# A change to a kernel

A Trainium2 kernel in Tile. Each change is traced through the code before it is run; then its result is given, and at the end why.

## The inputs

From the reference program:

~~~python
D_MODEL = 2048
BATCH = 1
SEQ = 256
DEPTH = 2
N_MIXERS = 2
BLOCK = 128
NEG_INF = -1e30
RMS_EPS = 1e-6
FOX_HEAD_DIM = 64
FOX_HEADS = D_MODEL // FOX_HEAD_DIM
FOX_WIDTH = FOX_HEADS * FOX_HEAD_DIM
FOX_IN = 4 * FOX_WIDTH + FOX_HEADS
SWA_HEAD_DIM = 64
SWA_Q_HEADS = D_MODEL // SWA_HEAD_DIM
SWA_KV_HEADS = SWA_Q_HEADS // 8
SWA_GROUP = SWA_Q_HEADS // SWA_KV_HEADS
SWA_WINDOW = 128
SWA_WIDTH = SWA_Q_HEADS * SWA_HEAD_DIM
SWA_KV_WIDTH = SWA_KV_HEADS * SWA_HEAD_DIM
SWA_IN = 2 * SWA_WIDTH + 2 * SWA_KV_WIDTH
ROPE_THETA = 500000.0
ROT_DIM = SWA_HEAD_DIM // 4
N_FOX_LAYERS = (DEPTH + 1) // 2
N_SWA_LAYERS = DEPTH // 2
kernel_name = "fox_swa_sink_interleaved_gated_hybrid"
_drawn_inputs = setup_inputs
def setup_inputs(seed: int = 0) -> dict:
    key = jax.random.key(seed)
    ks = jax.random.split(key, 10)
    x = jax.random.normal(ks[0], (BATCH, SEQ, D_MODEL), jnp.float32)
    norm_g = 1.0 + 0.02 * jax.random.normal(ks[1], (DEPTH, D_MODEL), jnp.float32)
    fox_w_in = jax.random.normal(ks[2], (N_FOX_LAYERS, D_MODEL, FOX_IN), jnp.float32) * D_MODEL ** -0.5
    fox_b_f = (jnp.linspace(1.0, 6.0, FOX_HEADS, dtype=jnp.float32)[None, :]
               + 0.1 * jax.random.normal(ks[3], (N_FOX_LAYERS, FOX_HEADS), jnp.float32))
    fox_w_out = jax.random.normal(ks[4], (N_FOX_LAYERS, FOX_WIDTH, D_MODEL), jnp.float32) * FOX_WIDTH ** -0.5
    swa_w_in = jax.random.normal(ks[5], (N_SWA_LAYERS, D_MODEL, SWA_IN), jnp.float32) * D_MODEL ** -0.5
    swa_sinks = 0.5 * jax.random.normal(ks[6], (N_SWA_LAYERS, SWA_Q_HEADS), jnp.float32)
    swa_w_out = jax.random.normal(ks[7], (N_SWA_LAYERS, SWA_WIDTH, D_MODEL), jnp.float32) * SWA_WIDTH ** -0.5
    final_g = 1.0 + 0.02 * jax.random.normal(ks[8], (D_MODEL,), jnp.float32)
    return {"x": x, "norm_g": norm_g, "fox_w_in": fox_w_in, "fox_b_f": fox_b_f,
            "fox_w_out": fox_w_out, "swa_w_in": swa_w_in, "swa_sinks": swa_sinks,
            "swa_w_out": swa_w_out, "final_g": final_g}
def setup_inputs(seed=0):
    import zlib
    import numpy as np
    out = dict(_drawn_inputs(seed))
    spreads = {}
    factors = {'norm_g': 6.62, 'swa_sinks': 60.662, 'final_g': 8.166}
    for name, (base, spread) in spreads.items():
        noise = np.random.default_rng([zlib.crc32(name.encode()), seed]).standard_normal(out[name].shape)
        drawn = base * np.exp(spread * noise) if base else spread * noise
        out[name] = __import__('jax').numpy.asarray(drawn.astype(out[name].dtype))
    for name, factor in factors.items():
        out[name] = (out[name] * factor).astype(out[name].dtype)
    return out
~~~

## The kernel

This version passes the check below.

~~~python
from contextlib import ExitStack
import numpy as np
import concourse.bass as bass
import concourse.tile as tile
from concourse import mybir
from concourse.masks import make_identity
from concourse._compat import with_exitstack
F32 = mybir.dt.float32
F32R = mybir.dt.float32r
AF = mybir.ActivationFunctionType
ALU = mybir.AluOpType
AX = mybir.AxisListType
P = 128
S = 256
D = 2048
KT = D // P
H = 32
HD = 64
KVH = 4
ROT = 16
EPS = 1e-6
HP = 200
WARM = 9
V_PARTS = (1, 1, 2, 3, 3, 3, 3)
QK_PARTS = (1, 1, 2, 4, 4, 4)
NORM0 = 82
ROWS0 = 10
FORGET = 6
FORGOT = 20
BIAS = 14
SCALE_DUE = 8
FOX_DUE = ((16, 34, 80), (32, 58, 106))
FOX_FIRST = ((46, 66, 90), (62, 82, 106))
FOX_LAST = ((14, 32, 80), (34, 72, 86))
SWA_DUE = ((16, 40, 52), (44, 64, 74))
SWA_LAST = ((26, 45, 56), (30, 56, 68))
WBUFS = 5
LOOK = WBUFS - 2
NEG = -1e30
LOWEST = -3.4e38
SCALE = HD ** -0.5
@with_exitstack
def trunk(
    ctx: ExitStack,
    tc: tile.TileContext,
    xt_d: bass.AP,
    xtok_d: bass.AP,
    g_d: bass.AP,
    bf_d: bass.AP,
    vf_d: bass.AP,
    fox_in_d: bass.AP,
    fox_out_d: bass.AP,
    swa_in_d: bass.AP,
    swa_out_d: bass.AP,
    sink_d: bass.AP,
    rope_d: bass.AP,
    tail_g_d: bass.AP,
    out_d: bass.AP,
    tail_d: bass.AP,
):
    nc = tc.nc
    def mm(*args, **kw):
        tc.keep_in_program_order(nc.tensor.matmul(*args, **kw))
    def transpose(out, in_, ident):
        tc.keep_in_program_order(nc.tensor.transpose(out, in_, ident))
    cpool = ctx.enter_context(tc.tile_pool(name="const", bufs=1))
    g_sb = cpool.tile([P, 3, KT], F32, name="g_sb")
    nc.scalar.dma_start(out=g_sb, in_=g_d)
    big = ctx.enter_context(tc.tile_pool(name="big", bufs=1))
    wpool = ctx.enter_context(tc.tile_pool(name="weights", bufs=WBUFS))
    work = ctx.enter_context(tc.tile_pool(name="work", bufs=2))
    dram = ctx.enter_context(tc.tile_pool(name="dram", bufs=1, space=bass.MemoryType.DRAM))
    ps_acc = ctx.enter_context(tc.tile_pool(name="ps_acc", bufs=4, space=bass.MemoryType.PSUM))
    ps_s = ctx.enter_context(tc.tile_pool(name="ps_s", bufs=2, space=bass.MemoryType.PSUM))
    ps_t = ctx.enter_context(tc.tile_pool(name="ps_t", bufs=1, space=bass.MemoryType.PSUM))
    ps_y = ctx.enter_context(tc.tile_pool(name="ps_y", bufs=1, space=bass.MemoryType.PSUM))
    xs = big.tile([P, KT, 2, S], F32R, name="xs")
    ys = big.tile([P, KT, 2, S], F32R, name="ys")
    xT = big.tile([P, KT, S], F32, name="xT")
    nc.scalar.dma_start(out=xT[:, 1:2, :], in_=xt_d[:, 1:2, :])
    nc.scalar.preload_act_table_set("natural_log_exp_and_others")
    clock = [0]
    due = {}
    def after(steps, fn):
        due.setdefault(clock[0] + max(steps, 1), []).append(fn)
    def tick():
        clock[0] += 1
        for fn in due.pop(clock[0], ()):
            with tc.high_priority(HP):
                fn()
    bf_sb = cpool.tile([H, 1], F32, name="bf_sb")
    nc.gpsimd.dma_start(out=bf_sb, in_=bf_d)
    ones = cpool.tile([P, P], F32, name="ones")
    nc.vector.memset(ones, 1.0)
    warm = ps_s.tile([P, 512], F32, tag="S", name="warm")
    for _ in range(WARM):
        mm(warm[:, 0:P], ones, ones, start=True, stop=True)
    def fill_where_not(ap, pattern, base, mult):
        nc.gpsimd.affine_select(
            out=ap, in_=ap, compare_op=ALU.is_ge, fill=NEG, base=base,
            pattern=pattern, channel_multiplier=mult,
        )
    def inv_rms(sums, name, columns):
        ps = ps_s.tile([P, 512], F32, tag="S", name=f"ps_{name}")
        for i, a in enumerate(sums):
            mm(ps[:, 0:S], ones, a, start=i == 0, stop=i == len(sums) - 1)
        n = S
        if columns:
            n = S + 2
            for th in range(2):
                for i, a in enumerate(sums):
                    mm(
                        ps[:, S + th : S + th + 1], a[:, th * P : (th + 1) * P], ones[:, 0:1],
                        start=i == 0, stop=i == len(sums) - 1,
                    )
        v = cpool.tile([P, S + 2], F32, tag="rms_v", name=f"v_{name}")[:, 0:n]
        nc.vector.tensor_scalar(v, ps[:, 0:n], 1.0 / D, EPS, op0=ALU.mult, op1=ALU.add)
        r = cpool.tile([P, S + 2], F32, tag="rms_r", name=f"r_{name}", bufs=2)[:, 0:n]
        nc.scalar.activation(r, v, AF.Ln)
        nc.scalar.activation(r, r, AF.Exp, scale=-0.5)
        t = cpool.tile([P, S + 2], F32, tag="rms_t", name=f"t_{name}")[:, 0:n]
        nc.vector.scalar_tensor_tensor(out=t, in0=r, scalar=-0.5, in1=r, op0=ALU.mult, op1=ALU.mult)
        nc.vector.tensor_mul(t, t, v)
        nc.vector.scalar_tensor_tensor(out=r, in0=t, scalar=1.5, in1=r, op0=ALU.add, op1=ALU.mult)
        return r
    def split_x(kt, layer):
        g = g_sb[:, layer, kt : kt + 1]
        nc.scalar.activation(xs[:, kt, 0, :], xT[:, kt, :], AF.Copy, scale=g)
        nc.vector.scalar_tensor_tensor(
            out=xs[:, kt, 1, :], in0=xT[:, kt, :], scalar=g, in1=xs[:, kt, 0, :].bitcast(F32),
            op0=ALU.mult, op1=ALU.subtract,
        )
    class Unit:
        def __init__(self, pieces, kind, consume, n=256, acts=None, halves=True, early=False, acc=None):
            self.kind, self.consume, self.n, self.halves = kind, consume, n, halves
            self.early, self.acc = early, acc or (ps_acc, "acc")
            self.acts = xs if acts is None else acts
            self.parts, kt = [], 0
            for src, sizes in pieces:
                off = 0
                for s in sizes:
                    self.parts.append((src, off, sum(sizes), kt, s))
                    off += s
                    kt += s
            assert kt == KT
            self.ps = [None, None]
    loaded = {}
    STAGES = (("row", S, 4), ("pts", 3 * P, 4), ("gt", 2 * S, 3), ("st", 6 * P, 2))
    state = {"after_norm": []}
    def load(unit, p):
        src, off, total, kt0, s = unit.parts[p]
        n = unit.n
        if off == 0:
            for tag, size, bufs in STAGES:
                if unit.early and total * n <= size:
                    raw = work.tile([P, size], F32, tag=tag, name="wraw", bufs=bufs)
                    break
            else:
                raw = wpool.tile([P, 2048], F32, tag="wraw", name="wraw", bufs=3)
            raw = raw[:, 0 : total * n].rearrange("p (k n) -> p k n", n=n)
            nc.sync.dma_start(out=raw, in_=src)
            unit.raw = raw
        raw = unit.raw[:, off : off + s, :]
        w = wpool.tile([P, 2048], F32R, tag="w", name="w")
        w = w[:, 0 : 2 * s * n].rearrange("p (k h n) -> p k h n", h=2, n=n)
        state["split"] = nc.scalar.copy(w[:, :, 0, :], raw)
        nc.vector.tensor_tensor(
            out=w[:, :, 1, :], in0=raw, in1=w[:, :, 0, :].bitcast(F32), op=ALU.subtract
        )
        loaded[unit, p] = w
    def block(unit, p, c):
        _, _, _, kt0, s = unit.parts[p]
        w, a = loaded[unit, p], unit.acts
        if p == 0:
            pool, tag = unit.acc
            unit.ps[c] = pool.tile([P, 512], F32, tag=tag, name="acc")
        n = unit.n if unit.kind == "tok" else S
        both, ps = unit.ps[c], unit.ps[c][:, 0:n]
        cs = slice(c * P, (c + 1) * P)
        def operands(i):
            kt = kt0 + i
            if unit.kind == "tok":
                return a[:, kt, 0, cs], a[:, kt, 1, cs], w[:, i]
            return w[:, i, 0, cs], w[:, i, 1, cs], a[:, kt]
        first, last = kt0 == 0, kt0 + s == KT
        ops = [operands(i) for i in range(s)]
        if unit.halves:
            for i, (sh, _, mv) in enumerate(ops):
                mm(both, sh, mv.rearrange("p h n -> p (h n)"), start=first and i == 0, stop=False)
                if i % 2:
                    tick()
            if s % 2:
                tick()
            for i, (_, sl, mv) in enumerate(ops):
                mm(ps, sl, mv[:, 0, :], start=False, stop=last and i == s - 1)
                if i % 2:
                    tick()
        else:
            for i, (sh, sl, mv) in enumerate(ops):
                mm(ps, sh, mv[:, 0, :], start=first and i == 0, stop=False)
                mm(ps, sh, mv[:, 1, :], start=False, stop=False)
                mm(ps, sl, mv[:, 0, :], start=False, stop=last and i == s - 1)
                tick()
        if p == len(unit.parts) - 1:
            unit.consume(c, unit.ps[c])
    def low_half(ps):
        s = work.tile([P, S], F32, tag="row", name="half", bufs=4)
        nc.scalar.copy(s, ps[:, S : 2 * S])
        return s
    def whole(src, kind, consume, **kw):
        return Unit([(src[q], [4, 4]) for q in range(2)], kind, consume, **kw)
    def silu(z):
        e = work.tile([P, 2, S], F32, tag="gate_e", name="gate_e", bufs=1)[:, 0 : z.shape[1], :]
        nc.scalar.activation(e, z, AF.Abs)
        nc.scalar.activation(e, e, AF.Exp, scale=-1.0)
        nc.scalar.activation(e, e, AF.Ln, bias=1.0)
        nc.vector.scalar_tensor_tensor(
            out=e, in0=z, scalar=0.0, in1=e, op0=ALU.min, op1=ALU.subtract
        )
        nc.scalar.activation(e, e, AF.Exp)
        nc.vector.tensor_mul(z, z, e)
    def gate_consumer(get_r, group, singly=False):
        def consume(c, ps):
            if c == 0:
                group.gt = work.tile([P, 2, S], F32, tag="gt", name="gt", bufs=3)
                group.gates = [None, None]
            g = group.gt[:, c, :]
            nc.vector.tensor_add(g, ps[:, 0:S], low_half(ps))
            nc.vector.tensor_mul(g, g, get_r()[:, 0:S])
            if singly:
                silu(group.gt[:, c : c + 1, :])
                group.gates[c] = g
            elif c == 1:
                silu(group.gt)
                group.gates = [group.gt[:, j, :] for j in range(2)]
        return consume
    BLK = ((slice(0, P), 0), (slice(P, 3 * P), 1))
    def biased(pss, bias, scale):
        st = work.tile([P, 2, 3 * P], F32, tag="st", name="st")
        mx = work.tile([P, 2, 2], F32, tag="mx", name="mx")
        for hh in range(2):
            for rng, qb in BLK:
                nc.vector.tensor_tensor_reduce(
                    out=st[:, hh, rng], in0=pss[hh][:, rng], in1=bias(hh, rng), scale=scale,
                    scalar=LOWEST, op0=ALU.add, op1=ALU.max, accum_out=mx[:, qb, hh : hh + 1],
                )
        return st, mx
    def exps(st, nm):
        l = work.tile([P, 2, 2], F32, tag="l", name="l")
        for hh in range(2):
            for rng, qb in BLK:
                nc.scalar.activation(
                    st[:, hh, rng], st[:, hh, rng], AF.Exp,
                    bias=nm[:, qb, hh : hh + 1], accum_out=l[:, qb, hh : hh + 1],
                )
        return l
    def normalise(st, l):
        rl = work.tile([P, 2, 2], F32, tag="rl", name="rl")
        nc.vector.reciprocal(rl, l)
        for hh in range(2):
            for rng, qb in BLK:
                nc.vector.tensor_scalar_mul(st[:, hh, rng], st[:, hh, rng], rl[:, qb, hh : hh + 1])
    TOP, BOTTOM = slice(0, HD), slice(HD, P)
    def stack_q(t):
        q2 = work.tile([P, 2, S], F32R, tag="q2", name="q2")
        for hh, (w, other) in enumerate(((TOP, BOTTOM), (BOTTOM, TOP))):
            nc.scalar.copy(q2[w, hh, :], t[w, :])
            nc.vector.tensor_sub(q2[other, hh, :], t[w, :], q2[w, hh, :].bitcast(F32))
        return q2
    def score(pss, q2, kk):
        for rng, qb in BLK:
            keys = rng.stop - rng.start
            for hh in range(2):
                q = q2[:, hh, qb * P : (qb + 1) * P]
                for part in range(2):
                    mm(
                        pss[hh][:, rng], q, kk[hh][:, part, 0:keys],
                        start=part == 0, stop=part == 1,
                    )
    class Pair:
        def __init__(self, kt, scores, v_of, gate, prepare=None):
            self.kt, self.scores, self.v_of, self.gate = kt, scores, v_of, gate
            self.prepare = prepare
            self.pts = [None, None]
        def early(self):
            self.bias = self.prepare()
        def s(self):
            self.st = self.scores()
        def t(self, hh):
            pt = ps_t.tile([P, 512], F32, tag="T", name="pt")
            for b in range(3):
                transpose(pt[:, b * P : (b + 1) * P], self.st[:, hh, b * P : (b + 1) * P], ident)
            self.pts[hh] = work.tile([P, 3 * P], F32, tag="pts", name="pts", bufs=4)
            nc.scalar.copy(self.pts[hh], pt[:, 0 : 3 * P])
        def pv(self):
            psy = ps_y.tile([P, 512], F32, tag="Y", name="psy")
            for hh in range(2):
                o = psy[hh * HD : (hh + 1) * HD, :]
                mm(o[:, 0:S], self.v_of(0, hh), self.pts[hh][:, 0:S], start=True, stop=False)
                mm(o[:, P:S], self.v_of(1, hh), self.pts[hh][:, S : 3 * P], start=False, stop=True)
            yt = work.tile([P, S], F32, tag="row", name="yt", bufs=4)
            nc.vector.tensor_mul(yt, psy[:, 0:S], self.gate())
            nc.scalar.copy(ys[:, self.kt, 0, :], yt)
            nc.vector.tensor_sub(ys[:, self.kt, 1, :], yt, ys[:, self.kt, 0, :].bitcast(F32))
        def later(self, s, t, pv):
            if self.prepare is not None:
                after(s - BIAS, self.early)
            after(s, self.s)
            after(t, lambda: self.t(0))
            after(t + 4, lambda: self.t(1))
            after(pv, self.pv)
    fox_scope = tc.tile_pool(name="fox", bufs=2)
    fox = fox_scope.__enter__()
    r0 = lambda: state["r0"]
    negc_d = dram.tile([H, 3 * P], F32, name="negc_d")
    cq = fox.tile([P, 2, H], F32, name="cq", bufs=1)
    once = fox.tile([P, 2, 3 * P], F32, tag="bc", name="once").rearrange("p a b -> p (a b)")
    ones_row, z, a = (once[0:H, i * S : (i + 1) * S] for i in range(3))
    nc.gpsimd.memset(ones_row, 1.0)
    def forget(zt):
        pt = ps_t.tile([P, 512], F32, tag="T", name="pt_z")
        for th in range(2):
            transpose(pt[0:H, th * P : (th + 1) * P], zt[:, th, :], ident)
        nc.vector.tensor_scalar_add(z, pt[0:H, 0:S], bf_sb)
        nc.scalar.activation(a, z, AF.Abs)
        nc.scalar.activation(a, a, AF.Exp, scale=-1.0)
        nc.scalar.activation(a, a, AF.Ln, bias=1.0)
        nc.vector.scalar_tensor_tensor(out=z, in0=z, scalar=0.0, in1=a, op0=ALU.min, op1=ALU.subtract)
        c = fox.tile([H, S], F32, name="c", bufs=1)
        nc.vector.tensor_tensor_scan(c, ones_row, z, 0.0, op0=ALU.mult, op1=ALU.add)
        nc.vector.tensor_scalar_mul(a, c, -1.0)
        nc.gpsimd.dma_start(out=negc_d[:, 0:P], in_=a[:, 0:P])
        nc.gpsimd.dma_start(out=negc_d[:, P : 3 * P], in_=a)
        def back():
            pt = ps_t.tile([P, 512], F32, tag="T", name="pt_c")
            for th in range(2):
                transpose(pt[:, th * H : (th + 1) * H], c[:, th * P : (th + 1) * P], ident[0:H, 0:H])
            state["forgot"] = True
            nc.vector.tensor_copy(cq, pt[:, 0 : 2 * H].rearrange("p (t h) -> p t h", t=2))
        after(FORGOT, back)
    def scaled(out, ps, scale):
        nc.scalar.activation(out, ps[:, 0:256], AF.Copy, scale=scale)
        nc.vector.scalar_tensor_tensor(
            out=out, in0=ps[:, 256:512], scalar=scale, in1=out, op0=ALU.mult, op1=ALU.add
        )
    def when_normed(fn):
        if "r0" in state:
            fn()
        else:
            state["after_norm"].append(fn)
    class FoxGroup:
        def __init__(self, g):
            self.g = g
            self.qT, self.kT = [None, None], [None, None]
        def q(self, c, ps):
            t = fox.tile([P, S], F32, tag="q", name="q", bufs=2)
            nc.vector.tensor_add(t, ps[:, 0:S], low_half(ps))
            def rest():
                nc.vector.tensor_mul(t, t, state["r08"][:, 0:S])
                self.qT[c] = stack_q(t)
            when_normed(rest)
        def k(self, c, ps):
            t = fox.tile([P, S], F32, tag="k", name="k", bufs=2)
            nc.vector.tensor_add(t, ps[:, 0:S], low_half(ps))
            when_normed(lambda: self.k_rest(c, t))
        def k_rest(self, c, t):
            nc.vector.tensor_mul(t, t, r0()[:, 0:S])
            kk = fox.tile([P, 2, 2, S], F32R, tag="kk", name="kk", bufs=2)
            for hh, (w, other) in enumerate(((TOP, BOTTOM), (BOTTOM, TOP))):
                nc.scalar.copy(kk[w, hh, 0, :], t[w, :])
                nc.scalar.copy(kk[other, hh, 0, :], t[w, :])
                high = kk[w, hh, 0, :].bitcast(F32)
                nc.vector.tensor_sub(kk[w, hh, 1, :], t[w, :], high)
                nc.vector.tensor_sub(kk[other, hh, 1, :], t[w, :], high)
            self.kT[c] = kk
            if c == 0:
                p0, p1 = self.pair(0), self.pair(1)
                for pair, d in zip((p0, p1), {0: FOX_FIRST, 7: FOX_LAST}.get(self.g, FOX_DUE)):
                    pair.later(*d)
        def v(self, c, ps):
            if c == 0:
                self.vt = fox.tile([P, 2, 256], F32, tag="vg", name="vg")
                self.vg = [None, None]
            vg = self.vg[c] = self.vt[:, c, :]
            if self.g > 0:
                scaled(vg, ps, r0()[:, S + c : S + c + 1])
                return
            if c == 0:
                state["zt"] = fox.tile([P, 2, H], F32, name="zt", bufs=1)
            zt = state["zt"][:, c, :]
            nc.scalar.copy(vg, ps[:, 0:256])
            nc.scalar.copy(zt, ps[:, 256 : 256 + H])
            def rest():
                r = r0()[:, S + c : S + c + 1]
                nc.scalar.mul(zt, zt, r)
                nc.scalar.mul(vg, vg, r)
                if c == 1:
                    after(FORGET, lambda: forget(state["zt"]))
            when_normed(rest)
        def pair(self, j):
            h0 = 4 * self.g + 2 * j
            def bias():
                assert "forgot" in state
                bc = fox.tile([P, 2, 3 * P], F32, tag="bc", name="bc")
                nc.gpsimd.dma_start(out=bc, in_=negc_d[h0 : h0 + 2, :].partition_broadcast(P))
                nc.gpsimd.tensor_add(bc, bc, fmask.unsqueeze(1).to_broadcast([P, 2, 3 * P]))
                return bc
            def scores():
                pss = [ps_s.tile([P, 512], F32, tag="S", name="ps_s") for _ in range(2)]
                kk = self.kT[j]
                score(pss, self.qT[j], (kk[:, 0], kk[:, 1]))
                bc = made.bias
                st, mx = biased(pss, lambda hh, rng: bc[:, hh, rng], 1.0)
                c2 = cq[:, :, h0 : h0 + 2]
                nc.vector.tensor_add(mx, mx, c2)
                nc.vector.tensor_sub(mx, c2, mx)
                normalise(st, exps(st, mx))
                return st
            made = Pair(
                2 * self.g + j, scores,
                lambda b, hh: self.vg[b][:, (2 * j + hh) * HD : (2 * j + hh + 1) * HD],
                lambda: self.gates[j], bias,
            )
            return made
    def cut(source, sizes):
        ends = np.cumsum(sizes).tolist()
        return [(source(b - n, b), [n]) for b, n in zip(ends, sizes)]
    units = []
    for g in range(8):
        G = FoxGroup(g)
        if g == 0:
            uv = Unit(cut(lambda a, b: vf_d[:, a:b], V_PARTS), "tok", G.v, n=256 + H, halves=False, early=True)
            uq, uk = (
                Unit(
                    cut(lambda a, b, w=fox_in_d[i, 0]: w[a // 8][:, a % 8 : a % 8 + b - a], QK_PARTS),
                    "wgt", consume, early=True, acc=acc,
                )
                for i, consume, acc in ((0, G.q, None), (1, G.k, (ps_s, "S")))
            )
            units += [uv, uq, uk, whole(fox_in_d[3, g], "wgt", gate_consumer(r0, G))]
            continue
        uq = whole(fox_in_d[0, g], "wgt", G.q)
        uk = whole(fox_in_d[1, g], "wgt", G.k)
        ug = whole(fox_in_d[3, g], "wgt", gate_consumer(r0, G))
        uv = whole(fox_in_d[2, g], "tok", G.v)
        units += [uq, uk, ug, uv]
    def out_units(src, done):
        def consumer(u):
            def consume(c, ps):
                m = 2 * u + c
                nc.vector.tensor_add(xT[:, m, :], low_half(ps), xT[:, m, :])
                nc.vector.tensor_add(xT[:, m, :], ps[:, 0:S], xT[:, m, :])
                done(m)
            return consume
        first = [
            Unit(
                [(src[u, 0], [4, 4]), (src[u, 1][:, 0:4, :], [4]), (src[u, 1][:, 4:8, :], [4])],
                "wgt", consumer(u), acts=ys,
            )
            for u in range(2)
        ]
        return first + [whole(src[u], "wgt", consumer(u), acts=ys) for u in range(2, 8)]
    def square_into(sums, m):
        s = work.tile([P, S], F32, tag="row", name="sq", bufs=4)
        nc.scalar.activation(s, xT[:, m, :], AF.Square)
        if m == 0:
            acc = cpool.tile([P, S], F32, tag="ssq", name="acc", bufs=2)
            sums.append(acc)
            nc.gpsimd.tensor_copy(acc, s)
        else:
            nc.gpsimd.tensor_add(sums[0], sums[0], s)
    sums1, sums2 = [], []
    swa = None
    def to_layer1(m):
        split_x(m, 1)
        square_into(sums1, m)
        if m == KT - 1:
            def norm():
                nonlocal swa
                fox_scope.__exit__(None, None, None)
                swa = ctx.enter_context(tc.tile_pool(name="swa", bufs=2))
                state["r1"] = r = inv_rms(sums1, "n1", True)
                rope = swa.tile([P, 2, S], F32, name="rope_c", bufs=1)
                nc.sync.dma_start(out=rope, in_=rope_d)
                nc.vector.tensor_mul(rope, rope, r[:, 0:S].unsqueeze(1).to_broadcast([P, 2, S]))
                state["rr"] = rope
                after(20, tail_residual)
            after(10, norm)
    FM = KT - 2
    tail = {}
    def tail_residual():
        pt = ps_t.tile([P, 512], F32, tag="T", name="pt_r")
        for th in range(2):
            for j in range(2):
                o = (2 * th + j) * P
                transpose(pt[:, o : o + P], xT[:, FM + j, th * P : (th + 1) * P], ident)
        tail["x"] = swa.tile([P, 2, 2 * P], F32, name="tail_x", bufs=1)
        nc.scalar.copy(tail["x"], pt.rearrange("p (t f) -> p t f", t=2))
    def to_end(m):
        square_into(sums2, m)
        nc.scalar.mul(xT[:, m, :], xT[:, m, :], g_sb[:, 2, m : m + 1])
        if m == FM - 1:
            tail["g"] = work.tile([P, 2, S], F32, tag="gate_e", name="tail_g", bufs=1)[:, 0, :]
            nc.sync.dma_start(out=tail["g"], in_=tail_g_d.partition_broadcast(P))
            def columns():
                ps = ps_s.tile([P, 512], F32, tag="S", name="ps_cols")
                for th in range(2):
                    mm(
                        ps[:, th : th + 1], sums2[0][:, th * P : (th + 1) * P], ones[:, 0:1],
                        start=True, stop=True,
                    )
                tail["ss"] = work.tile([P, 2], F32, tag="mx", name="tail_ss")
                nc.vector.tensor_scalar(
                    tail["ss"], ps[:, 0:2], 1.0 / D, EPS, op0=ALU.mult, op1=ALU.add
                )
            after(16, columns)
    def finish(th, ps):
        t = slice(th * P, (th + 1) * P)
        x = tail["x"][:, th, :]
        nc.vector.tensor_add(x, ps[:, 0 : 2 * P], x)
        sq = work.tile([P, S], F32, tag="row", name="sq_t", bufs=4)
        ss, v, r, w = (work.tile([P, 1], F32, tag=f"tail{i}", name=f"tail{i}") for i in range(4))
        nc.scalar.activation(sq, x, AF.Square, accum_out=ss)
        nc.scalar.activation(r, ss, AF.Ln, scale=1.0 / D, bias=tail["ss"][:, th : th + 1])
        nc.scalar.activation(r, r, AF.Exp, scale=-0.5)
        nc.vector.tensor_scalar(
            v, ss, 1.0 / D, tail["ss"][:, th : th + 1], op0=ALU.mult, op1=ALU.add
        )
        diag = work.tile([P, S], F32, tag="row", name="diag", bufs=4)[:, 0:P]
        nc.vector.scalar_tensor_tensor(out=w, in0=r, scalar=-0.5, in1=r, op0=ALU.mult, op1=ALU.mult)
        nc.scalar.activation(diag, ident, AF.Copy, scale=r)
        nc.vector.tensor_scalar(w, w, v, 1.5, op0=ALU.mult, op1=ALU.add)
        nc.vector.tensor_scalar_mul(diag, diag, w)
        nc.vector.tensor_mul(r, r, w)
        def scale():
            rows = ps_s.tile([P, 512], F32, tag="S", name="rows")
            mm(rows[:, 0:P], ones, diag, start=True, stop=True)
            nc.vector.scalar_tensor_tensor(
                out=x, in0=x, scalar=r, in1=tail["g"], op0=ALU.mult, op1=ALU.mult
            )
            nc.scalar.dma_start(out=tail_d[th], in_=x)
            m0 = 0
            for i, n in enumerate((2, 4, 4, 2, 2)):
                for m in range(m0, m0 + n, 2):
                    nc.vector.tensor_mul(
                        xT[:, m : m + 2, t], xT[:, m : m + 2, t],
                        rows[:, 0:P].unsqueeze(1).to_broadcast([P, 2, P]),
                    )
                eng = (nc.sync, nc.scalar)[i % 2]
                eng.dma_start(out=out_d[th, :, m0 : m0 + n, :], in_=xT[:, m0 : m0 + n, t])
                m0 += n
        if th == 0:
            after(SCALE_DUE, scale)
        else:
            scale()
    fox_units = units
    first_out = out_units(fox_out_d, to_layer1)
    r1 = lambda: state["r1"]
    hr = ROT // 2
    PARTNER = [i ^ hr if i < ROT else i for i in range(32)]
    def rotate(ps, out):
        rr = state["rr"]
        t = swa.tile([P, S], F32, tag="rot_t", name="rot_t")
        nc.vector.tensor_add(t, ps[:, 0:S], low_half(ps))
        u = swa.tile([P, S], F32, tag="rot", name="rot")
        nc.vector.stream_shuffle(u, t, PARTNER)
        nc.vector.tensor_mul(t, t, rr[:, 0, :])
        nc.vector.tensor_mul(u, u, rr[:, 1, :])
        for o, w in out:
            nc.vector.tensor_add(o, t[w, :], u[w, :])
    def swa_k(c, ps):
        if c == 0:
            state["kk"] = swa.tile([P, KVH, 2, S], F32R, name="kk", bufs=1)
        kk = state["kk"][:, 2 * c : 2 * c + 2]
        ks = swa.tile([P, 2, S], F32, name="ks", bufs=1)
        rotate(ps, [(ks[TOP, 0, :], TOP), (ks[BOTTOM, 1, :], BOTTOM)])
        nc.scalar.copy(ks[BOTTOM, 0, :], ks[TOP, 0, :])
        nc.scalar.copy(ks[TOP, 1, :], ks[BOTTOM, 1, :])
        nc.scalar.copy(kk[:, :, 0, :], ks)
        nc.vector.tensor_sub(kk[:, :, 1, :], ks, kk[:, :, 0, :].bitcast(F32))
    def swa_v(c, ps):
        if c == 0:
            state["vs"] = swa.tile([P, 2, 256], F32, name="vs", bufs=1)
        scaled(state["vs"][:, c, :], ps, r1()[:, S + c : S + c + 1])
    class SwaGroup:
        def __init__(self, u):
            self.u = u
            self.qT = [None, None]
        def q(self, c, ps):
            t = swa.tile([P, S], F32, tag="qT", name="qT")
            rotate(ps, [(t, slice(0, P))])
            self.qT[c] = stack_q(t)
            if c == 0:
                p0, p1 = self.pair(0), self.pair(1)
                for pair, d in zip((p0, p1), SWA_LAST if self.u == 7 else SWA_DUE):
                    pair.later(*d)
        def pair(self, j):
            h0 = 4 * self.u + 2 * j
            kv = self.u // 2
            def scores():
                pss = [ps_s.tile([P, 512], F32, tag="S", name="ps_s2") for _ in range(2)]
                kk = state["kk"][:, kv]
                score(pss, self.qT[j], (kk, kk))
                st, mx = biased(pss, lambda hh, rng: smask[:, rng], SCALE)
                sk = sink[:, h0 : h0 + 2].unsqueeze(1).to_broadcast([P, 2, 2])
                nc.vector.tensor_tensor(out=mx, in0=mx, in1=sk, op=ALU.max)
                nc.vector.tensor_scalar_mul(mx, mx, -1.0)
                es = work.tile([P, 2, 2], F32, tag="es", name="es")
                nc.vector.tensor_add(es, mx, sk)
                nc.scalar.activation(es, es, AF.Exp)
                l = exps(st, mx)
                nc.vector.tensor_add(l, l, es)
                normalise(st, l)
                return st
            return Pair(
                2 * self.u + j, scores,
                lambda b, hh: state["vs"][:, b, kv * HD : (kv + 1) * HD],
                lambda: self.gates[j],
            )
    swa_units = [whole(swa_in_d[8], "wgt", swa_k), whole(swa_in_d[9], "tok", swa_v)]
    for u in range(8):
        G = SwaGroup(u)
        swa_units.append(whole(swa_in_d[u], "wgt", G.q))
        swa_units.append(whole(swa_in_d[10 + u], "wgt", gate_consumer(r1, G, u == 7)))
    last_out = out_units(swa_out_d, to_end)
    last_out[7] = whole(swa_out_d[7], "tok", finish, acts=ys, halves=False)
    XP = [(0,), (1,), (2, 3), (4, 5), (6, 7), (8, 9), (10, 11), (12, 13), (14, 15)]
    XF = [3, 6, 9, 9, 12, 13, 15, 16, 19]
    def load_x(q):
        kts = XP[q]
        nc.sync.dma_start(out=xT[:, kts[0] : kts[-1] + 1, :], in_=xt_d[:, kts[0] : kts[-1] + 1, :])
    ss0 = cpool.tile([P, 2, 4], F32, name="ss0")
    def square_x(th, j):
        t = work.tile([P, 2 * S], F32, tag="gt", name="xtok", bufs=3)
        nc.sync.dma_start(out=t, in_=xtok_d[th, :, j * 512 : (j + 1) * 512])
        nc.scalar.activation(t, t, AF.Square, accum_out=ss0[:, th, j : j + 1])
    def norm0():
        v, r, w = (work.tile([P, 2], F32, tag=f"n0{i}", name=f"n0{i}", bufs=1) for i in range(3))
        nc.vector.tensor_reduce(out=v, in_=ss0, op=ALU.add, axis=AX.X)
        nc.vector.tensor_scalar(v, v, 1.0 / D, EPS, op0=ALU.mult, op1=ALU.add)
        nc.scalar.activation(r, v, AF.Ln)
        nc.scalar.activation(r, r, AF.Exp, scale=-0.5)
        nc.vector.scalar_tensor_tensor(out=w, in0=r, scalar=-0.5, in1=r, op0=ALU.mult, op1=ALU.mult)
        nc.vector.tensor_mul(w, w, v)
        rows = cpool.tile([P, S + 2], F32, tag="rms_r", name="r_n0", bufs=2)
        r1 = rows[:, S : S + 2]
        nc.vector.scalar_tensor_tensor(out=r1, in0=w, scalar=1.5, in1=r, op0=ALU.add, op1=ALU.mult)
        diag = work.tile([P, S], F32, tag="row", name="diag0", bufs=4)
        for th in range(2):
            nc.vector.tensor_scalar_mul(diag[:, th * P : (th + 1) * P], ident, r1[:, th : th + 1])
        def along_rows():
            ps = ps_t.tile([P, 512], F32, tag="T", name="ps_n0")
            mm(ps[:, 0:S], ones, diag, start=True, stop=True)
            nc.scalar.copy(rows[:, 0:S], ps[:, 0:S])
            r08 = cpool.tile([P, S], F32, name="r08")
            nc.vector.tensor_scalar_mul(r08, ps[:, 0:S], SCALE)
            state["r0"], state["r08"] = rows, r08
            for fn in state["after_norm"]:
                fn()
        after(ROWS0, along_rows)
    def in_turn(units):
        return [(u, p) for u in units for p in range(len(u.parts))]
    def out_stream(units):
        a, b = units[0:2]
        early = [(a, 0), (a, 1), (a, 2), (b, 0), (b, 1), (b, 2), (a, 3), (b, 3)]
        return early + in_turn(units[2:])
    v0, q0, k0 = fox_units[0:3]
    start = [(u, p) for p in range(3) for u in (v0, q0, k0)]
    start += [(q0, 3), (k0, 3), (v0, 3), (v0, 4), (q0, 4), (k0, 4), (v0, 5), (v0, 6), (q0, 5), (k0, 5)]
    stream = (
        start + in_turn(fox_units[3:]) + out_stream(first_out) + in_turn(swa_units) + out_stream(last_out)
    )
    fetched = [0]
    def fetch(upto):
        while fetched[0] < min(upto, len(stream)):
            load(*stream[fetched[0]])
            fetched[0] += 1
    after(NORM0, norm0)
    for q in range(len(XP)):
        if q != 1:
            load_x(q)
        for k in XP[q]:
            split_x(k, 0)
        fetch(XF[q])
    for th in range(2):
        for j in range(4):
            square_x(th, j)
    ident = cpool.tile([P, P], F32, name="ident")
    make_identity(nc, ident)
    fmask = cpool.tile([P, 3 * P], F32, name="fmask")
    nc.gpsimd.memset(fmask, 0.0)
    fill_where_not(fmask[:, 0:P], [[-1, P]], 0, 1)
    fill_where_not(fmask[:, 2 * P : 3 * P], [[-1, P]], 0, 1)
    smask = cpool.tile([P, 3 * P], F32, name="smask")
    nc.gpsimd.tensor_copy(smask, fmask)
    fill_where_not(smask[:, P : 2 * P], [[1, P]], -1, -1)
    sink = cpool.tile([P, H], F32, name="sink")
    nc.gpsimd.dma_start(out=sink, in_=sink_d.partition_broadcast(P))
    prev = None
    for i, (u, p) in enumerate(stream):
        fetch(i + 1 + LOOK)
        if u is last_out[7]:
            if p == 0:
                block(*prev, 1)
            block(u, p, 0)
            continue
        block(u, p, 0)
        if prev is not None:
            block(*prev, 1)
        prev = (u, p)
    for p in range(len(last_out[7].parts)):
        block(last_out[7], p, 1)
def _units(w, n, per):
    k, cols = w.shape
    w = w.reshape(k // P // per, per, P, cols // n, n)
    return np.ascontiguousarray(w.transpose(3, 0, 2, 1, 4))
def _rope():
    half = ROT // 2
    inv = (np.float32(500000.0) ** (-np.arange(half, dtype=np.float32) / np.float32(half))).astype(np.float32)
    ang = inv[:, None] * np.arange(S, dtype=np.float32)[None, :]
    cos, sin = np.cos(ang), np.sin(ang)
    t = np.zeros((2, 2, HD, S), np.float32)
    t[0] = 1.0
    t[0, :, :half], t[0, :, half:ROT] = cos, cos
    t[1, :, :half], t[1, :, half:ROT] = -sin, sin
    return np.ascontiguousarray(t.reshape(2, P, S).transpose(1, 0, 2))
def _layout(x, norm_g, fox_w_in, fox_b_f, fox_w_out, swa_w_in, swa_sinks, swa_w_out, final_g):
    c = np.ascontiguousarray
    x, norm_g, final_g = np.asarray(x), np.asarray(norm_g), np.asarray(final_g)
    win, wout = np.asarray(fox_w_in)[0], np.asarray(fox_w_out)[0]
    sin, sout = np.asarray(swa_w_in)[0], np.asarray(swa_w_out)[0]
    xt = x[0].T.reshape(KT, P, S).transpose(1, 0, 2)
    g = np.concatenate([norm_g, final_g[None]], 0).reshape(3, KT, P).transpose(2, 0, 1)
    fox = _units(win[:, : 4 * D], 256, 8)
    vf = np.concatenate([win[:, 2 * D : 2 * D + 256], win[:, 4 * D :]], 1).reshape(KT, P, 256 + H)
    return {
        "xt": c(xt),
        "xtok": c(x[0].reshape(2, P, D)),
        "g": c(g),
        "bf": c(np.asarray(fox_b_f).reshape(H, 1)),
        "vf": c(vf.transpose(1, 0, 2)),
        "fox_in": fox.reshape(4, 8, *fox.shape[1:]),
        "fox_out": _units(wout, 256, 8),
        "swa_in": _units(sin, 256, 8),
        "swa_out": _units(sout, 256, 8),
        "sink": c(np.asarray(swa_sinks)[0]),
        "rope": _rope(),
        "tail_g": c(final_g[-2 * P :]),
    }
def kernel(**inputs):
    import concourse.bacc as _bacc
    import concourse.tile as _tile
    from concourse import mybir as _mybir
    from concourse.bass_utils import run_bass_kernel_spmd as _run
    nc = _bacc.Bacc("TRN2", target_bir_lowering=False, num_devices=1)
    arrays, args = {}, []
    for name, a in _layout(**inputs).items():
        arrays[f"in_{name}_dram"] = a
        args.append(nc.dram_tensor(f"in_{name}_dram", a.shape, _mybir.dt.from_np(a.dtype), kind="ExternalInput").ap())
    for i, shape in enumerate(((2, P, KT - 2, P), (2, P, 2 * P))):
        args.append(nc.dram_tensor(f"out_{i}_dram", shape, F32, kind="ExternalOutput").ap())
    with _tile.TileContext(nc) as tc:
        trunk(tc, *args)
    r = _run(nc, [arrays], core_ids=[0])
    a, b = (np.asarray(r.results[0][f"out_{i}_dram"]) for i in range(2))
    a = a.transpose(0, 3, 2, 1).reshape(S, D - 2 * P)
    return np.concatenate([a, b.reshape(S, 2 * P)], 1)[None]
~~~

## The check

Each version is built for the chip and then run in the instruction-level simulator with its race detector on. The run must end, and the outputs must be finite and agree with the reference within bounds. A version can fail by a data race, a semaphore race, a deadlock, NaN or inf, wrong values, a read of memory that it has not written, or a refusal by the build. The simulator fills memory that was never written with NaN and refuses most reads of bytes that still belong to an earlier tile. Tile gives a tile its slot at its first write; tiles of one tag take their slots in the order in which the code first writes them, while other ready work may be reordered; a deadlock over slots is found when the kernel is built. The race detector takes semaphore waits and drains, with what follows from them, as order. Queue order serves between TensorE's matmuls and transposes, except in the row-tile case below; on another engine it does not order a compute instruction's write after an earlier compute instruction's read, whatever the distance. It also counts as data races, when nothing orders them, two engines on one PSUM bank and 32-partition quadrant, reads included; two matmuls from different row tiles of one tiling mode into one bank and quadrant; and two Pool instructions in which different Q7 cores both read or both write the same 16 partitions, the cores being counted from each operand's start partition. A wait on an engine's compute instruction covers its earlier compute instructions. Most reads of SBUF or PSUM bytes last written under another tensor's name are refused, padding included.

## Change 1, to the kernel above

~~~diff
--- before.py
+++ after.py
@@ -24,7 +24,7 @@
 V_PARTS = (1, 1, 2, 3, 3, 3, 3)
 QK_PARTS = (1, 1, 2, 4, 4, 4)
 NORM0 = 82
-ROWS0 = 10
+SQ_LAG = 3
 FORGET = 6
 FORGOT = 20
 BIAS = 14
@@ -44,7 +44,6 @@
     ctx: ExitStack,
     tc: tile.TileContext,
     xt_d: bass.AP,
-    xtok_d: bass.AP,
     g_d: bass.AP,
     bf_d: bass.AP,
     vf_d: bass.AP,
@@ -629,35 +628,24 @@
     def load_x(q):
         kts = XP[q]
         nc.sync.dma_start(out=xT[:, kts[0] : kts[-1] + 1, :], in_=xt_d[:, kts[0] : kts[-1] + 1, :])
-    ss0 = cpool.tile([P, 2, 4], F32, name="ss0")
-    def square_x(th, j):
-        t = work.tile([P, 2 * S], F32, tag="gt", name="xtok", bufs=3)
-        nc.sync.dma_start(out=t, in_=xtok_d[th, :, j * 512 : (j + 1) * 512])
-        nc.scalar.activation(t, t, AF.Square, accum_out=ss0[:, th, j : j + 1])
+    ssq0 = cpool.tile([P, 2, S], F32, name="ssq0")
+    def square_x(j):
+        x2 = xT[:, 2 * j : 2 * j + 2, :]
+        if j == 0:
+            nc.scalar.activation(ssq0, x2, AF.Square)
+            return
+        sq = work.tile([P, 2, S], F32, tag="gt", name="sq", bufs=3)
+        nc.scalar.activation(sq, x2, AF.Square)
+        nc.vector.tensor_add(ssq0, ssq0, sq)
+        if j == 7:
+            nc.vector.tensor_add(ssq0[:, 0, :], ssq0[:, 0, :], ssq0[:, 1, :])
     def norm0():
-        v, r, w = (work.tile([P, 2], F32, tag=f"n0{i}", name=f"n0{i}", bufs=1) for i in range(3))
-        nc.vector.tensor_reduce(out=v, in_=ss0, op=ALU.add, axis=AX.X)
-        nc.vector.tensor_scalar(v, v, 1.0 / D, EPS, op0=ALU.mult, op1=ALU.add)
-        nc.scalar.activation(r, v, AF.Ln)
-        nc.scalar.activation(r, r, AF.Exp, scale=-0.5)
-        nc.vector.scalar_tensor_tensor(out=w, in0=r, scalar=-0.5, in1=r, op0=ALU.mult, op1=ALU.mult)
-        nc.vector.tensor_mul(w, w, v)
-        rows = cpool.tile([P, S + 2], F32, tag="rms_r", name="r_n0", bufs=2)
-        r1 = rows[:, S : S + 2]
-        nc.vector.scalar_tensor_tensor(out=r1, in0=w, scalar=1.5, in1=r, op0=ALU.add, op1=ALU.mult)
-        diag = work.tile([P, S], F32, tag="row", name="diag0", bufs=4)
-        for th in range(2):
-            nc.vector.tensor_scalar_mul(diag[:, th * P : (th + 1) * P], ident, r1[:, th : th + 1])
-        def along_rows():
-            ps = ps_t.tile([P, 512], F32, tag="T", name="ps_n0")
-            mm(ps[:, 0:S], ones, diag, start=True, stop=True)
-            nc.scalar.copy(rows[:, 0:S], ps[:, 0:S])
-            r08 = cpool.tile([P, S], F32, name="r08")
-            nc.vector.tensor_scalar_mul(r08, ps[:, 0:S], SCALE)
-            state["r0"], state["r08"] = rows, r08
-            for fn in state["after_norm"]:
-                fn()
-        after(ROWS0, along_rows)
+        state["r0"] = r = inv_rms([ssq0[:, 0, :]], "n0", True)
+        r08 = cpool.tile([P, S], F32, name="r08")
+        nc.vector.tensor_scalar_mul(r08, r[:, 0:S], SCALE)
+        state["r08"] = r08
+        for fn in state["after_norm"]:
+            fn()
     def in_turn(units):
         return [(u, p) for u in units for p in range(len(u.parts))]
     def out_stream(units):
@@ -682,9 +670,10 @@
         for k in XP[q]:
             split_x(k, 0)
         fetch(XF[q])
-    for th in range(2):
-        for j in range(4):
-            square_x(th, j)
+        if q >= SQ_LAG:
+            square_x(q - SQ_LAG)
+    for j in range(len(XP) - SQ_LAG, 8):
+        square_x(j)
     ident = cpool.tile([P, P], F32, name="ident")
     make_identity(nc, ident)
     fmask = cpool.tile([P, 3 * P], F32, name="fmask")
@@ -735,7 +724,6 @@
     vf = np.concatenate([win[:, 2 * D : 2 * D + 256], win[:, 4 * D :]], 1).reshape(KT, P, 256 + H)
     return {
         "xt": c(xt),
-        "xtok": c(x[0].reshape(2, P, D)),
         "g": c(g),
         "bf": c(np.asarray(fox_b_f).reshape(H, 1)),
         "vf": c(vf.transpose(1, 0, 2)),
~~~

### Trace

1. Hunks in order.
- Constants: `ROWS0` is removed and `SQ_LAG = 3` added.
- Signature: `xtok_d` is dropped, and the last hunk drops `"xtok"` from `_layout`.
- Squares: `ss0` and the token-major loads give way to `ssq0`, a [P, 2, 256] tile in const. `square_x(j)` now reads `xT` and takes temporaries in tag "gt" (3 slots).
- `norm0`: the column statistics, `diag` and the delayed `along_rows` (PSUM tag "T") are replaced by `inv_rms([ssq0[:, 0, :]], "n0", True)`. That call takes a PSUM tile of `ps_s`, tag "S", and const tags "rms_v", "rms_r" and "rms_t".
- Prologue: `square_x` runs inside the `XP` loop with a lag, and a trailing loop finishes it.

2. Signature and layout. `trunk(tc, *args)` is positional, and `_layout` yields xt, g, bf, vf and so on. With `xtok` gone from both sides, the order xt, g, bf still matches. `ROWS0` had its only use in the removed `after(ROWS0, along_rows)`. This closes.

3. Do the squares cover every k-tile after its load? At q=3, j=0 reads kts 0 and 1. kt 1 comes from the first `nc.scalar.dma_start` into `xT[:, 1:2, :]`, and kt 0 from `load_x(0)`. At q=5, j=2 reads kts 4 and 5, loaded at q=3. At q=8, j=5 reads kts 10 and 11, loaded at q=6. The trailing `range(6, 8)` covers 12 to 15. Eight pairs are covered, each written under the name `xT` before its read. `ssq0` is wholly written at j=0, then added to in place, and its halves are folded at j=7. The dependencies are tracked by Tile.

4. Can "gt" slots jam? Early weights also use "gt" when total·n is at most 512 and above 384. For q0 and k0 (n=256) that is part 2 (size 2, 512 elements), so there are two tiles, at stream indices 7 and 8. `XF[2] = 9` fetches them at q=2, before the first "gt" square (j=1, at q=4). Square j=1 takes the third slot. Square j=2 can take a slot once square j=1 has been added into `ssq0`, or once q0's raw tile is released, which needs the eighth "w" tile. With 5 "w" slots, that needs the first three stream parts consumed on both halves. Those blocks need only `xs` of early k-tiles and no statistics. Square j=3 likewise needs one free slot, from an earlier square or from k0's raw tile after the ninth "w". No cycle appears here.

5. Values of `inv_rms`. The ones matmul over one [P, 256] sum gives each token's total on all partitions in columns 0..255. The two single-column matmuls give per-token-partition totals in columns 256 and 257. That matches what `r0()[:, 0:S]` and `r0()[:, S + c : S + c + 1]` expect. The first matmul's columns are complete before the later `start=True` calls clear bits, and the Trainium skill's PSUM page states that `first_mm` clears bits and not data. The numbers would be right.

6. Which PSUM slot does `ps_n0` get, and when? `ps_s` has `bufs=2`, so tag "S" has two slots. Its tiles in code order are `warm`, then others before `norm0`. Unit k0 is built with `acc=(ps_s, "S")`, and `block` does `if p == 0: ... unit.ps[c] = pool.tile([P, 512], F32, tag=tag, name="acc")` for each c. So k0's two accumulators occupy both S slots from its part 0 until `unit.consume`, which runs only at `p == len(unit.parts) - 1`, that is part 5. Is `norm0` before or after that?

7. Counting ticks. In a halves block with s=1 there is one tick (the odd rule). With s=2 there is 1+1, and with s=4 there is 2+2. A non-halves block ticks once per i. So each block gives s ticks. The start stream and its cumulative sizes are: v0 1, q0 2, k0 3, v1 4, q1 5, k1 6, v2 8, q2 10, k2 12, q3 16, k3 20, v3 23, v4 26, q4 30, k4 34, v5 37, v6 40, q5 44, k5 48 (here a letter followed by a digit means unit and part). The loop issues `block(u, p, 0)` and then `block(*prev, 1)`.
- After iteration v6: c=0 total 40, c=1 total 37, so the clock is 77.
- Iteration q5: `block(q5, 0)` brings ticks 78 to 81, then `block(v6, 1)` brings 82 to 84.
- Iteration k5: `block(k5, 0)` brings 85 to 88, then `block(q5, 1)` brings 89 to 92.
- Next iteration (gate unit): its c=0 brings 93 to 96, then `block(k5, 1)` brings 97 to 100.

`after(NORM0, norm0)` is registered at clock 0, so it fires at tick 82, inside `block(v6, 1)` after its first k-tile.

8. State at tick 82. k0's c=0 accumulator still lacks `block(k5, 0)` and its c=1 accumulator lacks `block(k5, 1)`. Neither has been read by `G.k`. Both S slots are therefore live. `inv_rms` now emits `mm(ps[:, 0:S], ones, a, ...)` as the first write of a third concurrent "S" tile. `warm` was the earlier occupant, and its slot has already passed to a k0 accumulator, so it offers no free one.

9. Could the scheduler put those matmuls later? `mm` wraps every matmul in `tc.keep_in_program_order`, so on TensorE the `ps_n0` matmuls stand before the rest of `block(v6, 1)` and before `block(k5, 0)`. `tc.high_priority(HP)` raises them and does not move them later. A slot is freed only once the k0 c=0 accumulator has been read by `nc.vector.tensor_add(t, ps[:, 0:S], low_half(ps))`. Those reads follow part 5's matmuls, which stand behind `ps_n0` on the same engine. `ps_n0` waits for the slot, the slot waits for k5, and k5 waits for `ps_n0`. The cycle is closed.

10. Checking the step against the replaced code: `along_rows` ran at 82+10=92 and took `ps_t` tag "T", a separate one-slot pool that no accumulator holds. So k0's hold on S did not matter there. The only other S requests in the Fox phase come from `scores`, which are scheduled from `k_rest` of c=0 with at least 46 steps of delay, well past tick 100. Nothing in the old version asked for S between ticks 3 and 100.

11. Remaining places. `r_n0` in "rms_r" (2 slots) lives through the Fox layer, and n1 takes the other slot. "rms_v" and "rms_t" are used in turn. `ident` is no longer needed by `norm0`. `ssq0` adds 2 KiB per partition while `ss0` and the small n0 tiles leave, so growth is small. The ScalarE square and the VectorE adds have legal operands in SBUF.

12. Weighing. Layout, coverage, values and the "gt" rotation close. The new S tile at tick 82 meets two unfinished k0 accumulators in a two-slot tag, with TensorE order pinned. That is certain on every schedule and is met when slots are assigned at build. The forecast is a deadlock over PSUM slots.

Verdict before the run: it deadlocks (chance of passing: 3 in 100).

### Result

The version was refused by the build.

~~~text
ValueError: Not enough space for pool "fox" with 23.5 kb per partition, max_allocated=0 in MemoryType.SB. There was 21.875 kb per partition left
  Pool allocated at kernel.py:312
  line 751, in kernel: trunk(tc, *args)
~~~

## Trying a fix

The message says that "fox" needs 23.5 kb per partition and 21.875 kb is left, so 1.625 kb is missing. Counting "fox" (cq 0.25, bc 6, c 1, q 2, k 2, kk 8, vg 4, zt 0.25) gives 23.5, unchanged. The change's line `ssq0 = cpool.tile([P, 2, S], F32, name="ssq0")` adds 2 kb of const, more than `ss0` and the three small n0 tiles gave back. Step 11 waved this growth through. A repair can hold the sums in storage already reserved: "gate_e" is one 2 kb slot, first needed by a gate that itself needs `r0`. Steps 6 to 9 found a second fault, not reached by this build: `ps_n0` asks for a third "S" tile at tick 82. The idle tag "T" serves it, as it served the replaced code.

~~~diff
--- before.py
+++ after.py
@@ -100,6 +100,7 @@
             pattern=pattern, channel_multiplier=mult,
         )
-    def inv_rms(sums, name, columns):
-        ps = ps_s.tile([P, 512], F32, tag="S", name=f"ps_{name}")
+    def inv_rms(sums, name, columns, acc=None):
+        pool, tag = acc or (ps_s, "S")
+        ps = pool.tile([P, 512], F32, tag=tag, name=f"ps_{name}")
         for i, a in enumerate(sums):
             mm(ps[:, 0:S], ones, a, start=i == 0, stop=i == len(sums) - 1)
@@ -629,5 +630,5 @@
         kts = XP[q]
         nc.sync.dma_start(out=xT[:, kts[0] : kts[-1] + 1, :], in_=xt_d[:, kts[0] : kts[-1] + 1, :])
-    ssq0 = cpool.tile([P, 2, S], F32, name="ssq0")
+    ssq0 = work.tile([P, 2, S], F32, tag="gate_e", name="ssq0", bufs=1)
     def square_x(j):
         x2 = xT[:, 2 * j : 2 * j + 2, :]
@@ -641,5 +642,5 @@
             nc.vector.tensor_add(ssq0[:, 0, :], ssq0[:, 0, :], ssq0[:, 1, :])
     def norm0():
-        state["r0"] = r = inv_rms([ssq0[:, 0, :]], "n0", True)
+        state["r0"] = r = inv_rms([ssq0[:, 0, :]], "n0", True, (ps_t, "T"))
         r08 = cpool.tile([P, S], F32, name="r08")
         nc.vector.tensor_scalar_mul(r08, r[:, 0:S], SCALE)
~~~

Without the 2 kb in const, 23.875 kb should be left for the 23.5 kb of "fox". The first `silu` comes after `norm0` has read `ssq0`. "T" has no user before tick 82; `forget` follows at tick 90 and `back` at 110, while the first bias is prepared at 88+32=120, so its assertion holds. The earlier Fox timing and the squares' rotation through "gt" are the remaining risks; neither shows a cycle, so passing is likely. Chance of passing: 87 in 100.

The patched version passed the check.

The run confirms that the pools fit and that the check passes; the patched version was not run on a chip. The patch cures the fault: the 2 kb are gone from const. It gives up nothing of the change; the first `gate_e` tile now waits for the last read of `ssq0`. The two mends ran together, so the need for tag "T" is not proven. Folding the sums into one [P, S] tile of tag "ssq" would be another place.

## Why change 1 failed

The rule comes from the build's message: a scoped pool must fit in what the pools still open leave of each partition. The Trainium skill's SBUF page gives the limit as about 208 KiB usable. Apart from storage that both versions reserve, the old statistics kept `ss0` in const and three small tiles in work, 128 bytes with padding, and by the message's figure the "fox" pool then fitted with a margin of 0.25 kb.

On a chip. The build refuses this version, so no program exists and nothing reaches a chip.

The trace in hindsight. Step 11 went wrong: "`ssq0` adds 2 KiB per partition while `ss0` and the small n0 tiles leave, so growth is small." It treated 2048 bytes against 128 as small without forming the total.

The total can be formed. With 32-byte padding, `big` takes 81920 bytes, `weights` 65536, `work` 29184 and `const` 13792, together 190432. From 208 KiB, 212992 bytes, that leaves 22560, less than the 24064 of "fox". The message's figure is 160 bytes lower still. The same sum before the change leaves 24480, so it fitted by a few hundred bytes.

Step 10's "between ticks 3 and 100" is slightly off: k0's second accumulator is first written after tick 6. Its "at least 46 steps of delay" holds for group 0 alone: `FOX_DUE` starts at 16 and `FOX_LAST` at 14, though those later groups still come past tick 100.

The S-slot deadlock of steps 6 to 9 was never run by itself, because the build stopped at the space check. Its tick count and slot count recount correctly, so it is likely a second real fault. The patched version takes `ps_n0` from tag "T" and does not have it.

To carry over. When a change adds a tile to a pool that stays open while a later scoped pool must still fit, add both up in bytes against the SBUF limit before calling the growth small. Here 2 KiB exceeded a margin of 0.25 kb.
